# A change to a kernel

A Trainium2 kernel in raw Bass. Each change is traced through the code before it is run; then its result is given, and at the end why.

## The inputs

From the reference program:

~~~python
D_MODEL = 1024
BATCH = 1
SEQ = 128
DEPTH = 1
DEC_BATCH = 1
DEC_SEQ = 512
PAST_LEN = 128
GRID_W = 64
D_CONV = D_MODEL // 2
CONV_GROUPS = 8
CONV_WIDTH = 3
GLA_HEADS = 4
GLA_DV = (D_MODEL - D_CONV) // GLA_HEADS
GLA_DK = GLA_DV // 2
GLA_DK_TOT = GLA_HEADS * GLA_DK
GLA_DV_TOT = GLA_HEADS * GLA_DV
GLA_LOW_RANK = 16
GLA_TAU = 16.0
GLA_CHUNK = 64
N_EXPERTS = 16
EC_CAPACITY_FACTOR = 2
D_EXPERT = 1024
N_MOD = 6
EPS = 1e-6
SPLIT_SIZES = (D_CONV, D_CONV, D_CONV, GLA_DK_TOT, GLA_DK_TOT, GLA_DV_TOT, GLA_DV_TOT, 2 * GLA_LOW_RANK)
P_TOT = 3 * D_CONV + 2 * GLA_DK_TOT + 2 * GLA_DV_TOT + 2 * GLA_LOW_RANK
kernel_name = "hybrid_conv_gla_ec_moe_diffusion_step"
_drawn_inputs = setup_inputs
def setup_inputs(seed: int = 0) -> dict:
    key = jax.random.key(seed)
    ks = jax.random.split(key, 24)
    nrm = lambda k, shape, s: jax.random.normal(k, shape, jnp.float32) * s
    D = D_MODEL
    return {
        "x_prompt": nrm(ks[0], (BATCH, SEQ, D), 1.0),
        "x_sample": nrm(ks[1], (DEC_BATCH, DEC_SEQ, D), 1.0),
        "state_gla_fwd": nrm(ks[2], (DEC_BATCH, DEPTH, GLA_HEADS, GLA_DK, GLA_DV), 0.5),
        "state_gla_bwd": nrm(ks[3], (DEC_BATCH, DEPTH, GLA_HEADS, GLA_DK, GLA_DV), 0.5),
        "c": nrm(ks[4], (DEC_BATCH, D), 1.0),
        "c_ctx": nrm(ks[5], (D,), 1.0),
        "w_mod": nrm(ks[6], (DEPTH, D, N_MOD * D), 0.5 * D ** -0.5),
        "b_mod": nrm(ks[7], (DEPTH, N_MOD * D), 0.02),
        "g_norm1": 1.0 + nrm(ks[8], (DEPTH, D), 0.02),
        "g_norm2": 1.0 + nrm(ks[9], (DEPTH, D), 0.02),
        "w_in": nrm(ks[10], (DEPTH, D, P_TOT), D ** -0.5),
        "w_conv": nrm(ks[11], (DEPTH, CONV_WIDTH, D_CONV), CONV_WIDTH ** -0.5),
        "b_conv": nrm(ks[12], (DEPTH, D_CONV), 0.02),
        "w_a_up_f": nrm(ks[13], (DEPTH, GLA_LOW_RANK, GLA_DK_TOT), GLA_LOW_RANK ** -0.5),
        "b_a_f": 1.0 + nrm(ks[14], (DEPTH, GLA_DK_TOT), 0.5),
        "w_a_up_b": nrm(ks[15], (DEPTH, GLA_LOW_RANK, GLA_DK_TOT), GLA_LOW_RANK ** -0.5),
        "b_a_b": 1.0 + nrm(ks[16], (DEPTH, GLA_DK_TOT), 0.5),
        "g_gla_norm": 1.0 + nrm(ks[17], (DEPTH, GLA_HEADS, GLA_DV), 0.02),
        "w_out": nrm(ks[18], (DEPTH, D, D), D ** -0.5),
        "w_router": nrm(ks[19], (DEPTH, D, N_EXPERTS), D ** -0.5),
        "w_gate": nrm(ks[20], (DEPTH, N_EXPERTS, D, D_EXPERT), D ** -0.5),
        "w_up": nrm(ks[21], (DEPTH, N_EXPERTS, D, D_EXPERT), D ** -0.5),
        "w_down": nrm(ks[22], (DEPTH, N_EXPERTS, D_EXPERT, D), D_EXPERT ** -0.5),
        "g_final": 1.0 + nrm(ks[23], (D,), 0.02),
    }
def setup_inputs(seed=0):
    import zlib
    import numpy as np
    out = dict(_drawn_inputs(seed))
    spreads = {}
    factors = {'state_gla_fwd': 8.0,
     'state_gla_bwd': 8.0,
     'g_norm2': 7.779,
     'b_conv': 8.0,
     'g_gla_norm': 8.0,
     'g_final': 2.898}
    for name, (base, spread) in spreads.items():
        noise = np.random.default_rng([zlib.crc32(name.encode()), seed]).standard_normal(out[name].shape)
        drawn = base * np.exp(spread * noise) if base else spread * noise
        out[name] = __import__('jax').numpy.asarray(drawn.astype(out[name].dtype))
    for name, factor in factors.items():
        out[name] = (out[name] * factor).astype(out[name].dtype)
    return out
~~~

## The kernel

This version passes the check below. Parts that the changes do not touch are left out, as marked.

~~~python
from contextlib import ExitStack
import concourse.bass as bass
from concourse import mybir
F32 = mybir.dt.float32
F32R = mybir.dt.float32r
U32 = mybir.dt.uint32
I32 = mybir.dt.int32
ALU = mybir.AluOpType
ACT = mybir.ActivationFunctionType
AX = mybir.AxisListType
P = 128
D = 1024
KC = D // P
T_LAT, T_CTX = 512, 128
T = T_LAT + T_CTX
NT = T // P
HALF = T // 2
GRID_W = 64
CH = D // 2 // P
H, DK, DV = 4, 64, 128
C = 64
NCH, NCH_LAT = T // C, T_LAT // C
LR = 16
TAU = 16.0
E = 16
CAP_L, CAP_C = 2 * T_LAT // E, 2 * T_CTX // E
SLOTS = CAP_L + CAP_C
# ... lines 28 to 30 left out
R_BMOD, R_G1, R_G2, R_C, R_CONV, R_BCONV, R_GLA, R_BA = 0, 48, 56, 64, 80, 92, 96, 100
R_ALL = 104
WORK = 16512
RING_SLOTS = 8
SLOT = 4 * D * 4
RING = 229368 // 32 * 32 - RING_SLOTS * SLOT
A_X = WORK
A_CONST = A_X + 20480
A_G2B = A_CONST + 3680
# ... lines 40 to 58 stand in the diff
B_GC = B_G + 2048
B_AT = B_GC + 2048
B_ATC = B_AT + 2048
B_Y = B_ATC + 1024
# ... lines 63 to 75 stand in the diff
    jobs += ["att0", "att1", "mod4", "mod5", "modT4", "mod6", "modT5", "mod7", "modT6", "mod8", "modT7", "mod9",
# ... lines 77 to 82 left out
JOBS = first_phase_jobs()
# ... lines 84 to 89 stand in the diff
          w_a_up_f, b_a_f, w_a_up_b, b_a_b, g_gla_norm, w_out, w_router, w_gate, w_up, w_down, g_final,
          y_prompt, y_sample, new_f, new_b):
    ctx = ExitStack()
    with ctx:
        def at(name, offset, shape, dt=F32):
            return nc.alloc_sbuf_tensor_at(name, shape, dt, offset=offset)
        def sem(name):
            return ctx.enter_context(nc.semaphore(name))
# ... lines 98 to 107 left out
        ident = small("ident", [P, P])
# ... lines 109 to 120 left out
        logits = small("logits", [P, NT, E])
# ... lines 122 to 128 stand in the diff
        qd = at("qd", R_QD, [P, H, T])
# ... lines 130 to 157 stand in the diff
        act_l = at("act_l", B_G, [P, 512])
# ... lines 159 to 163 left out
        y_hi = at("y_hi", B_YH, [P, 2, 2, 512], F32R)
# ... lines 165 to 171 stand in the diff
        topv_c = at("topv_c", RTK + 3584, [E, P])
        topi_l = at("topi_l", RTK + 4096, [E, P], U32)
        topi_c = at("topi_c", RTK + 4608, [E, P], U32)
        selr = at("selr", RTK + 5120, [E, 5, P])
        hn = nc.dram_tensor("hn", [T, D], F32, kind="Internal").ap()
        square_out = at("square_out", RING, [P, 2, D])
# ... lines 178 to 184 stand in the diff
            smax_ready probs_ready probsT_ready selr_ready idx_ready state_out fin_state dve_chain act_chain
            pool_chain gu_used dl_done d_used xTp_done xT_lat xT_ctx xT_zero gul_done silu_lat silu_ctx act_l_ready
            act_c_ready aTp_l aTp_c aT_ready aTc_ready y_read yhi_ready ylo_ready oh_ready sc_done sc_added
# ... lines 188 to 194 stand in the diff
         exp_ready, smax_ready, probs_ready, probsT_ready, selr_ready, idx_ready, state_out, fin_state, dve_chain,
         act_chain, pool_chain, gu_used, dl_done, d_used, xTp_done, xT_lat, xT_ctx, xT_zero, gul_done, silu_lat, silu_ctx,
         act_l_ready, act_c_ready, aTp_l, aTp_c, aT_ready, aTc_ready, y_read, yhi_ready, ylo_ready, oh_ready,
# ... lines 198 to 204 stand in the diff
        read_by = {"prm": [(param_ready, 1)], "alow": [(alow_ready, 1)], "pT": [(probsT_ready, 1)]}
# ... lines 206 to 208 left out
        for t in range(NT):
# ... lines 210 to 213 left out
            read_by[f"oT{t}"] = [(yb_ready, t + 1)]
# ... lines 215 to 221 stand in the diff
            read_by[f"ks{h}"] = [(ksT_ready, h + 1)]
            read_by[f"og{h}"] = [(og_act, h + 1)]
# ... lines 224 to 234 left out
        def tile(t):
            return slice(t * P, (t + 1) * P)
        def claim(pe, name):
            n = job(name)
            if n >= 4:
                for signal, value in read_by[JOBS[n - 4]]:
                    pe.wait_ge(signal, value)
            return pairs[n % 4]
        def result(eng, name):
            eng.wait_ge(job_done, job(name) + 1)
            return pairs[job(name) % 4]
        def halves(ap):
            return ap.rearrange("p (s n) -> p s n", s=2)[:, :, 0:HALF]
        def split(ap):
            return ap.rearrange("p (s n) -> p s n", s=2)
# ... lines 250 to 266 left out
        @block.sync
# ... lines 268 to 302 stand in the diff
            sp.dma_start(new_b[0, 0].rearrange("h d v -> d h v"), final_state[DK:P, :, :]).then_inc(state_out, 16)
            def load_expert(e, k):
                for u in range(6):
# ... lines 306 to 308 left out
                    if n >= RING_SLOTS:
                        if u < 2:
                            sp.wait_ge(d_used, 2 * e - 3 + u)
                        else:
# ... lines 313 to 323 stand in the diff
                        w[0, bass.ds(e, 1), rows, :].rearrange("o r n -> (o r) n")
                    sp.dma_start(ring[n % RING_SLOTS][:, :, :], src.rearrange("(k p) n -> p k n", p=P)
                                 ).then_inc(w_full[n % RING_SLOTS], 16)
            body_loop(sp, load_expert)
            sp.dma_start(gfin[:, :], g_final.partition_broadcast(P)).then_inc(gfin_in, 16)
            sp.wait_ge(fin_out, 16 * NT)
        @block.gpsimd
        def _(pool):
            g = nc.gpsimd
            steps = [0]
            def link(ins):
                steps[0] += 1
                ins.then_inc(pool_chain, 1)
                pool.wait_ge(pool_chain, steps[0])
            g.memset(silu_c[:, :, :], 0.0).then_inc(silu_zero, 1)
            g.memset(eps_col[:, :], EPS)
            g.memset(one_col[:, :], 1.0)
            link(g.memset(ident[:, :], 0.0))
# ... lines 342 to 348 stand in the diff
            pool.wait_ge(mask_ready, 2)
            link(g.memset(keep_f[:, :], 1.0))
            link(g.affine_select(out=keep_f[:, :], in_=keep_f[:, :], compare_op=ALU.is_ge, fill=0.0, base=0,
                                 pattern=[[1, P]], channel_multiplier=-1))
            g.memset(keep_f[0:C, C:P], 0.0).then_inc(mask_ready, 1)
            pool.wait_ge(mask_ready, 3)
            link(g.memset(keep_b[:, :], 1.0))
            link(g.affine_select(out=keep_b[:, :], in_=keep_b[:, :], compare_op=ALU.is_ge, fill=0.0, base=0,
# ... lines 357 to 362 stand in the diff
            g.iota(iota_f[:, :], pattern=[[1, 512]], base=0, channel_multiplier=0,
                   allow_small_or_imprecise_dtypes=True).then_inc(iota_ready, 1)
            pool.wait_ge(hn_out[0], 48)
            pool.wait_ge(hn_out[1], 32)
            for e in range(E):
                if e >= 2:
                    pool.wait_ge(xTp_done, e - 1)
                g.indirect_dma_start(xs[:, e % 2, :], None, hn[:, :],
# ... lines 371 to 373 left out
        def _(act):
            a = nc.scalar
            steps = [0]
            def link(ins):
                steps[0] += 1
                ins.then_inc(act_chain, 1)
                act.wait_ge(act_chain, steps[0])
            for r0, src in (
# ... lines 382 to 398 stand in the diff
                         param[:, R_C:R_C + 2 * KC].rearrange("p (v k) -> p v k", v=2), ACT.Silu
                         ).then_inc(silu_ready, 1)
            def mod_row(u):
                pp = result(act, f"mod{u}")
                if u >= 2:
                    act.wait_ge(job_done, job(f"modT{u - 2}") + 1)
                a.activation(mod_rows[:, u % 2, :], pp[:, 0:512], ACT.Copy).then_inc(modrow_ready, 1)
            def square_sum(t):
# ... lines 407 to 413 stand in the diff
                    act.wait_ge(ss_ready, t - 1)
# ... lines 415 to 433 stand in the diff
                if h:
                    act.wait_ge(ks_ready, h)
                a.activation(split(work_b[:, :]), halves(pp), ACT.Abs, bias=param[:, R_BA + h:R_BA + h + 1]
                             ).then_inc(abs_ready, 1)
                act.wait_ge(abs_ready, h + 1)
                link(a.activation(work_b[:, :], work_b[:, :], ACT.Exp, scale=-1.0))
                a.activation(work_b[:, :], work_b[:, :], ACT.Ln, bias=one_col[:, 0:1]).then_inc(softplus_ready, 1)
                act.wait_ge(cum_ready, 2 * (h + 1))
                a.activation(work_a[:, :], work_b[:, :], ACT.Exp, scale=1.0 / TAU).then_inc(exp_b_ready, 1)
                a.activation(work_d[:, :], work_b[:, :], ACT.Exp, scale=-1.0 / TAU).then_inc(exp_mb_ready, 1)
                a.activation(dec[0:DK, h, :], work_b[0:DK, C - 1:T:C], ACT.Exp, scale=1.0 / TAU)
                a.activation(dec[DK:P, h, :], work_b[DK:P, 0:T:C], ACT.Exp, scale=1.0 / TAU).then_inc(dec_ready, 1)
                act.wait_ge(diff_ready, h + 1)
                a.activation(work_a[:, :], work_a[:, :], ACT.Exp, scale=1.0 / TAU).then_inc(exp_d_ready, 1)
            def ks_turn(h):
# ... lines 449 to 477 stand in the diff
                a.activation(split(og_sb[:, j, :]), halves(pp), ACT.Silu).then_inc(og_act, 1)
            for n in KV_ORDER:
# ... lines 480 to 482 left out
                src = pp[:, 0:512].rearrange("p (h n) -> p h n", h=H)
# ... lines 484 to 559 left out
            for t in range(NT):
                act.wait_ge(fin_ready, t + 1)
                dst = y_sample[0, tile(t), :] if t < NT - 1 else y_prompt[0]
                act.dma_start(dst, x_sb[:, t, :]).then_inc(fin_out, 16)
        @block.vector
        def _(dve):
            v = nc.vector
            steps = [0]
            def link(ins):
                steps[0] += 1
                ins.then_inc(dve_chain, 1)
                dve.wait_ge(dve_chain, steps[0])
# ... lines 572 to 584 left out
            def modulation(u):
                pp = result(dve, f"modT{u}")
                src = pp[:, 0:512].rearrange("p (j g r) -> p j r g", j=4, g=4)[:, :, 0:2, :]
                cols = slice(4 * u, 4 * u + 4)
# ... lines 589 to 593 left out
            def scales(dst, chunk, g_row, u):
                dve.wait_ge(mod_ready, u)
                v.scalar_tensor_tensor(out=dst[:, :, :], in0=mod[:, chunk:chunk + KC, :], scalar=1.0,
                                       in1=param[:, g_row:g_row + KC].unsqueeze(2).to_broadcast([P, KC, 2]),
                                       op0=ALU.add, op1=ALU.mult).then_inc(scale_ready, 1)
# ... lines 599 to 603 left out
            normalise(1)
# ... lines 605 to 610 stand in the diff
                pp = result(dve, f"xT{t}")
                for k in range(KC // 2, KC):
                    ins = v.tensor_scalar(hT[:, k, tile(t)], pp[:, k * P:(k + 1) * P],
                                          scale1[:, k, vec(t):vec(t) + 1], mod[:, k, vec(t):vec(t) + 1],
                                          ALU.mult, ALU.add)
# ... lines 616 to 631 stand in the diff
                                ALU.add, ALU.min).then_inc(min_ready, 1)
                dve.wait_ge(min_ready, h + 1)
                dve.wait_ge(softplus_ready, h + 1)
                link(v.tensor_tensor(work_a[:, :], work_a[:, :], work_b[:, :], ALU.subtract))
                v.tensor_tensor_scan(work_b[0:DK, :], scan_mask[0:DK, :], work_a[0:DK, :], 0.0,
                                     ALU.mult, ALU.add).then_inc(cum_ready, 1)
# ... lines 638 to 646 stand in the diff
                                work_b[0:DK, C - 1:T:C].unsqueeze(2).to_broadcast([DK, NCH, C]),
                                chunks(work_b[0:DK, :]), ALU.subtract)
# ... lines 649 to 674 stand in the diff
                for lo, hi, width in ((0, T_LAT, GRID_W), (T_LAT, T, T_CTX)):
                    y = yT[:, j, lo:hi].rearrange("p (r w) -> p r w", w=width)
# ... lines 677 to 679 left out
                    ins = v.scalar_tensor_tensor(out=y[:, :, :width - 1], in0=x[:, :, 1:], scalar=w2,
# ... lines 681 to 689 stand in the diff
                                ).then_inc(og_ready, 1)
            dve.wait_ge(job_done, job("og3") + 1)
            v.memset(states[0:DK, NCH_LAT, :, :], 0.0).then_inc(state_step, 1)
            v.memset(states[DK:P, NCH - 1, :, :], 0.0).then_inc(state_step, 1)
            def state(n, d):
                rows = slice(0, DK) if d == 0 else slice(DK, P)
                m = n + 1 if d == 0 else n - 1
                last = (n == NCH - 1 and d == 0) or (n == NCH_LAT and d == 1)
                dst = final_state[rows] if last else states[rows, m]
# ... lines 699 to 720 left out
            def att_mask(t):
                pp = result(dve, f"att{t}")
                if t >= 2:
                    dve.wait_ge(job_done, job(f"o{t - 2}") + 1)
                for d, keep in enumerate((keep_f, keep_b)):
                    v.copy_predicated(att_sb[:, t % 2, d, :, :],
# ... lines 727 to 732 stand in the diff
                modulation(u)
            scales(scale2, 4 * KC, R_G2, 10)
            heads = lambda ap: ap.rearrange("p (h n) -> p h n", h=H)
            def head_norm(t):
                dve.wait_ge(o_sq, t + 1)
                v.tensor_reduce(hrms[:, 0, :], heads(norm_sq[:, :]), AX.X, ALU.add).then_inc(o_sum, 1)
# ... lines 739 to 829 left out
            src = pp[:, 0:4 * E].rearrange("p (q n two) -> p q n two", q=4, two=2)
            dst = pair_cols[:, :, :].rearrange("p (q o) n -> p q o n", o=2)
# ... lines 832 to 838 left out
            def tokens(e, k):
                dve.wait_ge(xT_lat, e + 1)
                src = pairs[2][:, :].rearrange("p (b n) -> p b n", b=2)[:, :, 0:4 * SLOTS].rearrange(
                    "p b (k s) -> p b k s", s=SLOTS)[:, :, :, CAP_L:SLOTS]
                dst = xT[:, k % 2, :, CAP_L:SLOTS].rearrange("p (b k) s -> p b k s", b=2)
# ... lines 844 to 847 left out
            def add_back(base, n):
                t, half = n // 2, n % 2
                cols = slice(half * 512, (half + 1) * 512)
# ... lines 851 to 909 left out
            for t in range(NT):
# ... lines 911 to 914 left out
                v.scalar_tensor_tensor(out=x_sb[:, t, :], in0=x_sb[:, t, :], scalar=rms[:, 5, t:t + 1],
                                       in1=gfin[:, :], op0=ALU.mult, op1=ALU.mult).then_inc(fin_ready, 1)
        @block.tensor
        def _(pe):
# ... lines 919 to 927 stand in the diff
            done = [0]
            def end(ins, name):
                assert JOBS[done[0]] == name, (JOBS[done[0]], name)
                done[0] += 1
                ins.then_inc(job_done, 1)
            def turn_params():
                pe.wait_ge(prm_in, 160)
# ... lines 935 to 946 left out
            def mod_turn(u):
                pe.wait_ge(modrow_ready, u + 1)
                pp = claim(pe, f"modT{u}")
                for j in range(4):
                    ins = turn(pp[:, tile(j)], mod_rows[:, u % 2, tile(j)], ident[:, :])
                end(ins, f"modT{u}")
            def turn_rows(name, ready, t):
                pe.wait_ge(xr_ready, ready)
                pp = claim(pe, name)
# ... lines 956 to 988 stand in the diff
            mod_products(1)
# ... lines 990 to 1023 stand in the diff
                    turn_ks(3)
            pe.wait_ge(ksT_ready, H)
# ... lines 1026 to 1146 left out
            def scatter(base, n):
                t, half = n // 2, n % 2
                kind = vec(t)
# ... lines 1150 to 1156 left out
            def weights(e, k, u):
                n = 6 * k + u
                slot = n % RING_SLOTS
# ... lines 1160 to 1269 left out
~~~

## The check

Each version is built for the chip and then run in the instruction-level simulator with its race detector on. The run must end, and the outputs must be finite and agree with the reference within bounds. A version can fail by a data race, a semaphore race, a deadlock, NaN or inf, wrong values, a read of memory that it has not written, or a refusal by the build. The simulator fills memory that was never written with NaN and refuses most reads of bytes that still belong to an earlier tile.

## Change 1, to the kernel above

~~~diff
--- before.py
+++ after.py
@@ -40,19 +40,19 @@
 A_GFIN = A_G2B + 8192
 A_P2 = A_GFIN + 4096
 R_HT = RING
-R_U = R_HT + 20480
+R_HLO = R_HT + 20480
+R_U = R_HLO + 20480
 R_QD = R_U + 10240
 R_KD = R_QD + 10240
 R_KST = R_KD + 10240
-R_V = R_KST + 10240
-R_ATT = R_V + 10240
-R_FIN = R_ATT + 8192
-P1_SLOT0 = 5
+R_V = RING + 7 * SLOT
+R_FIN = R_V + 10240
+R_ALOW = R_FIN + 2048
+P1_SLOTS = (5, 6, 4, 3)
 W_YT = A_P2
-W_QK = W_YT + 10240
-W_G1B = W_YT + 20480
-W_XR = W_G1B + 8192
-W_H2T1 = W_XR + 8192
+W_KS = W_YT + 10240
+W_HI = W_YT + 20480
+W_XR = W_HI + 16384
 B_XS = A_P2
 B_XT = B_XS + 8192
 B_G = B_XT + 6144
@@ -63,13 +63,13 @@
 B_YH = B_Y + 8192
 B_OH = B_YH + 8192
 B_IOTA = B_OH + 5120
-assert B_IOTA + 2048 <= RING and W_H2T1 + 4096 <= RING
+assert B_IOTA + 2048 <= RING and W_XR + 8192 <= RING
 def first_phase_jobs():
-    jobs = ["prm", "mod0", "mod1", "modT0", "mod2", "modT1", "mod3", "modT2", "modT3"]
-    jobs += [f"xT{t}" for t in range(NT)]
-    jobs += ["alow", "q0", "k0", "la0", "la1"]
+    jobs = ["prm", "mod0", "mod1", "modT0", "mod2", "modT1", "modT2", "xT0", "xT1", "mod3", "modT3"]
+    jobs += [f"xT{t}" for t in range(2, NT)]
+    jobs += ["q0", "q1", "alow", "k0", "k1", "la0", "la1"]
     jobs += [f"v{t}" for t in range(NT)]
-    jobs += ["ks0", "ks1", "q1", "k1", "la2", "la3"]
+    jobs += ["la2", "la3", "ks0", "ks1"]
     jobs += [f"xc{j}" for j in range(CH)] + ["ks2", "ks3"]
     jobs += [f"xv{j}" for j in range(CH)] + [f"xb{j}" for j in range(CH)] + [f"og{j}" for j in range(H)]
     jobs += [f"kv{n}" for n in KV_ORDER]
@@ -84,6 +84,12 @@
 UNITS = (["mod0", "mod1", "mod2", "mod3", "qk", "v", "xc", "xv", "xb", "og"]
          + [f"mod{u}" for u in range(4, 10)] + ["wo0", "wo1", "mod10", "mod11"])
 IN_COLS = {"xb": 0, "xc": 512, "xv": 1024, "qk": 1536, "v": 2048, "og": 2560}
+SPLITS = [(name, j) for name in ("qk", "v", "xc", "xv", "xb", "og") for j in range(4)]
+CHUNK_JOBS = {"qk": ("q0", "q1", "k0", "k1"), "v": ("v4",) * 4,
+              **{name: tuple(f"{name}{j}" for j in range(4)) for name in ("xc", "xv", "xb", "og")}}
+def unit_place(n):
+    last = n - (len(UNITS) - 2)
+    return (n % 2, n // 2) if last < 0 else (2 + last, 0)
 def job(name):
     return JOBS.index(name)
 def build(nc, x_prompt, x_sample, s_fwd, s_bwd, c, c_ctx, w_mod, b_mod, g_norm1, g_norm2, w_in, w_conv, b_conv,
@@ -122,7 +128,9 @@
         w_router_sb = small("w_router_sb", [P, KC, E])
         gate2b = at("gate2b", A_G2B, [P, 2, D])
         gfin = at("gfin", A_GFIN, [P, D])
-        hT = at("hT", R_HT, [P, KC, T])
+        hT = at("hT", R_HLO, [P, KC, T])
+        hT_lo = at("hT_lo", R_HLO, [P, KC, T], F32R)
+        hT_hi = at("hT_hi", R_HT, [P, KC, T], F32R)
         states = at("states", R_HT, [P, NCH, H, DV])
         u_sb = at("u_sb", R_U, [P, CH, T])
         og_sb = at("og_sb", R_U, [P, H, T])
@@ -130,28 +138,30 @@
         kd = at("kd", R_KD, [P, H, T])
         ksT = at("ksT", R_KST, [P, NT, H, P])
         v_sb = at("v_sb", R_V, [P, NT, H * DV])
-        att_sb = at("att_sb", R_ATT, [P, 2, 2, H, P])
+        att_sb = at("att_sb", W_HI + 8192, [P, 2, 2, H, P])
+        w_hi = at("w_hi", W_HI, [P, KC, 512], F32R)
         final_state = at("final_state", R_FIN, [P, H, DV])
-        p1w = [at(f"p1w{i}", RING + (P1_SLOT0 + i) * SLOT, [P, KC, 512]) for i in range(3)]
+        p1w = [at(f"p1w{i}", RING + slot * SLOT, [P, KC, 512]) for i, slot in enumerate(P1_SLOTS)]
+        w_lo = [at(f"w_lo{i}", RING + P1_SLOTS[i] * SLOT, [P, KC, 512], F32R) for i in range(2)]
         yT = at("yT", W_YT, [P, KC, T])
-        qk_rep = at("qk_rep", W_QK, [P, 2, 2, T])
-        gate1b = at("gate1b", W_G1B, [P, 2, D])
-        work_d = at("work_d", W_G1B, [P, T])
-        scan_mask = at("scan_mask", W_G1B + 2560, [P, T])
-        a_lowT = at("a_lowT", W_G1B + 5120, [P, T])
+        ks_row = at("ks_row", W_KS, [P, 2, T])
+        scan_mask = at("scan_mask", W_KS + 5120, [P, T])
+        work_d = at("work_d", W_KS + 7680, [P, T])
+        gate1b = at("gate1b", W_HI, [P, 2, D])
+        a_lowT = at("a_lowT", R_ALOW, [P, T])
         xr = at("xr", W_XR, [P, 2, D])
-        work_a = at("work_a", W_H2T1, [P, T])
-        norm_r = at("norm_r", W_H2T1, [P, H * P])
-        keep_f = at("keep_f", W_H2T1 + 2560, [P, P])
-        keep_b = at("keep_b", W_H2T1 + 3072, [P, P])
-        param_rows = at("param_rows", W_H2T1 + 3584, [R_ALL, P])
-        w_tail = at("w_tail", A_GFIN, [P, KC, 2 * LR])
-        work_b = at("work_b", A_GFIN + 1024, [P, T])
-        silu_c = at("silu_c", A_G2B + 6144 , [P, KC, 32])
+        work_a = at("work_a", W_XR, [P, T])
+        work_b = at("work_b", W_XR + 2560, [P, T])
+        norm_r = at("norm_r", W_XR, [P, H * P])
+        norm_sq = at("norm_sq", W_XR + 2048, [P, H * P])
         w_decay = at("w_decay", A_G2B, [P, H, P])
         mod_rows = at("mod_rows", A_G2B + 2048, [P, 2, 512])
-        norm_sq = at("norm_sq", A_GFIN + 1024, [P, H * P])
-        h2T = [at("h2T_0", A_GFIN, [P, KC, P]), at("h2T_1", W_H2T1, [P, KC, P])]
+        silu_c = at("silu_c", A_G2B + 6144, [P, KC, 32])
+        keep_f = at("keep_f", A_G2B + 7168, [P, P])
+        keep_b = at("keep_b", A_G2B + 7680, [P, P])
+        w_tail = at("w_tail", A_GFIN, [P, KC, 2 * LR])
+        param_rows = at("param_rows", A_GFIN + 1024, [R_ALL, P])
+        h2T = [at("h2T_0", A_GFIN, [P, KC, P]), at("h2T_1", W_HI + 8192, [P, KC, P])]
         ring = [at(f"ring{i}", RING + i * SLOT, [P, 4, D]) for i in range(RING_SLOTS)]
         xs = at("xs", B_XS, [SLOTS, 2, D])
         xT = at("xT", B_XT, [P, 2, KC, 96])
@@ -165,7 +175,7 @@
         oh_l = at("oh_l", B_OH, [P, 2, 512], F32R)
         oh_c = at("oh_c", B_OH + 4096, [P, 2, P], F32R)
         iota_f = at("iota_f", B_IOTA, [P, 512])
-        RTK = RING + (P1_SLOT0 + 2) * SLOT
+        RTK = RING + 7 * SLOT
         probs = at("probs", RTK, [P, NT, E])
         probsT = at("probsT", RTK + 512, [E, T])
         topv_l = at("topv_l", RTK + 3072, [E, P])
@@ -178,7 +188,7 @@
         pairs = [ctx.enter_context(nc.psum_tensor(f"pair{i}", [P, 2 * 512], F32)) for i in range(4)]
         names = """job_done prm_in tail_in st_in p1_used const_ready mask_ready param_ready silu_ready o_sum o_mean o_root
             silu_zero decay_zero modrow_ready mod_sum mod_ready scale_ready ss_ready mean_ready root_ready
-            xr_ready hT_low hT_high alow_ready qk_first qk_second abs_ready min_ready softplus_ready cum_ready
+            xr_ready hT_low hT_high hT_hi_ready hT_ready whi_ready wlo_ready alow_ready qk_first qk_second abs_ready min_ready softplus_ready cum_ready
             exp_b_ready exp_mb_ready dec_ready diff_ready exp_d_ready ks_ready ksT_ready v_sb_ready xc_ready
             u_ready conv_mid conv_ready ya_ready og_act og_ready kv_ready state_step att_ready o_sq o_norm
             yb_ready g1_ready g2_ready wo_read x2_ready h2_low h2_high lg_ready exp_ready
@@ -188,7 +198,7 @@
             fss_ready fmean_ready froot_ready gfin_in fin_ready fin_out iota_ready""".split()
         (job_done, prm_in, tail_in, st_in, p1_used, const_ready, mask_ready, param_ready, silu_ready, o_sum, o_mean, o_root,
          silu_zero, decay_zero, modrow_ready, mod_sum, mod_ready, scale_ready, ss_ready, mean_ready, root_ready,
-         xr_ready, hT_low, hT_high, alow_ready, qk_first, qk_second, abs_ready, min_ready, softplus_ready, cum_ready,
+         xr_ready, hT_low, hT_high, hT_hi_ready, hT_ready, whi_ready, wlo_ready, alow_ready, qk_first, qk_second, abs_ready, min_ready, softplus_ready, cum_ready,
          exp_b_ready, exp_mb_ready, dec_ready, diff_ready, exp_d_ready, ks_ready, ksT_ready, v_sb_ready, xc_ready,
          u_ready, conv_mid, conv_ready, ya_ready, og_act, og_ready, kv_ready, state_step, att_ready, o_sq,
          o_norm, yb_ready, g1_ready, g2_ready, wo_read, x2_ready, h2_low, h2_high, lg_ready,
@@ -198,7 +208,7 @@
          sc_done, sc_added, fss_ready, fmean_ready, froot_ready, gfin_in, fin_ready, fin_out,
          iota_ready) = [sem(n) for n in names]
         x_in = [sem(f"x_in{t}") for t in range(NT)]
-        p1_full = [sem(f"p1_full{i}") for i in range(3)]
+        p1_full = [sem(f"p1_full{i}") for i in range(4)]
         w_full = [sem(f"w_full{i}") for i in range(RING_SLOTS)]
         xs_full = [sem(f"xs_full{i}") for i in range(2)]
         hn_out = [sem(f"hn_out{i}") for i in range(2)]
@@ -215,7 +225,7 @@
             read_by[f"wo{t}"] = [(wo_read, t + 1)]
             read_by[f"x2T{t}"] = [(h2_low, t + 1), (h2_high, t + 1)]
             read_by[f"lg{t}"] = [(lg_ready, t + 1)]
-        for i, n in enumerate(("q0", "k0", "q1", "k1")):
+        for i, n in enumerate(("q0", "q1", "k0", "k1")):
             read_by[n] = [(qk_first, i + 1), (qk_second, i + 1)]
         for h in range(H):
             read_by[f"la{h}"] = [(abs_ready, h + 1), (min_ready, h + 1)]
@@ -268,35 +278,43 @@
         def _(sp):
             def load_unit(n):
                 name = UNITS[n]
-                if n >= 3:
-                    sp.wait_ge(p1_used, n - 2)
+                place, turns = unit_place(n)
+                if turns:
+                    sp.wait_ge(p1_used, n - 1)
                 if name.startswith("mod"):
                     src = w_mod[0, :, 512 * int(name[3:]):512 * (int(name[3:]) + 1)]
                 elif name.startswith("wo"):
                     src = w_out[0, :, 512 * int(name[2:]):512 * (int(name[2:]) + 1)]
                 else:
                     src = w_in[0, :, IN_COLS[name]:IN_COLS[name] + 512]
-                sp.dma_start(p1w[n % 3][:, :, :], src.rearrange("(k p) n -> p k n", p=P)).then_inc(p1_full[n % 3], 16)
+                sp.dma_start(p1w[place][:, :, :], src.rearrange("(k p) n -> p k n", p=P)).then_inc(p1_full[place], 16)
+            sp.dma_start(param_rows[R_C:R_C + KC, :], c[0].rearrange("(r p) -> r p", p=P)).then_inc(prm_in, 16)
+            sp.dma_start(param_rows[R_C + KC:R_C + 2 * KC, :], c_ctx.rearrange("(r p) -> r p", p=P)).then_inc(prm_in, 16)
+            sp.dma_start(param_rows[R_GLA:R_GLA + H, :], g_gla_norm[0]).then_inc(prm_in, 16)
+            sp.dma_start(param_rows[R_BA:R_BA + H, 0:DK], b_a_f[0].rearrange("(h d) -> h d", d=DK)).then_inc(prm_in, 16)
+            sp.dma_start(param_rows[R_BA:R_BA + H, DK:P], b_a_b[0].rearrange("(h d) -> h d", d=DK)).then_inc(prm_in, 16)
             load_unit(0)
-            load_unit(1)
             for t in range(NT):
                 src = x_sample[0, tile(t), :] if t < NT - 1 else x_prompt[0]
                 sp.dma_start(x_sb[:, t, :], src).then_inc(x_in[t], 16)
-            load_unit(2)
+            for n in range(1, 4):
+                load_unit(n)
             sp.dma_start(w_tail[:, :, :], w_in[0, :, P_TOT - 2 * LR:].rearrange("(k p) n -> p k n", p=P)
                          ).then_inc(tail_in, 16)
+            load_unit(4)
+            sp.wait_ge(decay_zero, 1)
+            for r in range(0, P, 2 * LR):
+                sp.dma_start(w_decay[r:r + LR, :, 0:DK], w_a_up_f[0].rearrange("r (h d) -> r h d", d=DK)
+                             ).then_inc(tail_in, 16)
+                sp.dma_start(w_decay[r + LR:r + 2 * LR, :, DK:P], w_a_up_b[0].rearrange("r (h d) -> r h d", d=DK)
+                             ).then_inc(tail_in, 16)
             sp.dma_start(w_router_sb[:, :, :], w_router[0].rearrange("(k p) n -> p k n", p=P)).then_inc(tail_in, 16)
-            load_unit(3)
-            sp.wait_ge(decay_zero, 1)
-            sp.dma_start(w_decay[0:LR, :, 0:DK], w_a_up_f[0].rearrange("r (h d) -> r h d", d=DK)).then_inc(tail_in, 16)
-            sp.dma_start(w_decay[LR:2 * LR, :, DK:P], w_a_up_b[0].rearrange("r (h d) -> r h d", d=DK)
-                         ).then_inc(tail_in, 16)
-            for n in range(4, 13):
+            for n in range(5, 12):
                 load_unit(n)
             sp.wait_ge(job_done, job("og3") + 1)
             sp.dma_start(states[0:DK, 0, :, :], s_fwd[0, 0].rearrange("h d v -> d h v")).then_inc(st_in, 16)
             sp.dma_start(states[DK:P, NCH_LAT - 1, :, :], s_bwd[0, 0].rearrange("h d v -> d h v")).then_inc(st_in, 16)
-            for n in range(13, len(UNITS) - 1):
+            for n in range(12, len(UNITS) - 2):
                 load_unit(n)
             sp.wait_ge(fin_state, 1)
             sp.dma_start(new_f[0, 0].rearrange("h d v -> d h v"), final_state[0:DK, :, :]).then_inc(state_out, 16)
@@ -313,11 +331,12 @@
                             sp.wait_ge(gu_used, 2 * e - 1 + (u - 2) // 2)
                     elif n == 0:
                         sp.wait_ge(yb_ready, NT)
+                        load_unit(len(UNITS) - 2)
+                        load_unit(len(UNITS) - 1)
+                    elif n == P1_SLOTS[3]:
+                        sp.wait_ge(p1_used, len(UNITS))
+                    elif n == 7:
                         sp.wait_ge(state_out, 32)
-                    elif n == P1_SLOT0:
-                        load_unit(len(UNITS) - 1)
-                        sp.wait_ge(p1_used, len(UNITS))
-                    elif n == P1_SLOT0 + 2:
                         sp.wait_ge(idx_ready, 2)
                     rows = slice(half * 512, (half + 1) * 512)
                     src = w[0, e, rows, :] if isinstance(e, int) else \
@@ -342,7 +361,6 @@
             g.affine_select(out=ident[:, :], in_=ident[:, :], compare_op=ALU.not_equal, fill=1.0, base=0,
                             pattern=[[-1, P]], channel_multiplier=1).then_inc(const_ready, 1)
             g.memset(w_decay[:, :, :], 0.0).then_inc(decay_zero, 1)
-            g.memset(a_lowT[:, :], 0.0).then_inc(decay_zero, 1)
             link(g.memset(scan_mask[:, :], 1.0))
             g.memset(scan_mask[0:DK, 0:T:C], 0.0).then_inc(mask_ready, 1)
             g.memset(scan_mask[DK:P, C - 1:T:C], 0.0).then_inc(mask_ready, 1)
@@ -357,6 +375,7 @@
                                  pattern=[[-1, P]], channel_multiplier=1))
             g.memset(keep_b[C:P, 0:C], 0.0).then_inc(mask_ready, 1)
             pool.wait_ge(mask_ready, 4)
+            pool.wait_ge(job_done, job("og3") + 1)
             g.memset(att_sb[:, :, :, :, :], 0.0).then_inc(mask_ready, 1)
             pool.wait_ge(mask_ready, 5)
             pool.wait_ge(idx_ready, 2)
@@ -382,17 +401,10 @@
                 (R_BMOD, b_mod[0].rearrange("(r p) -> r p", p=P)),
                 (R_G1, g_norm1[0].rearrange("(r p) -> r p", p=P)),
                 (R_G2, g_norm2[0].rearrange("(r p) -> r p", p=P)),
-                (R_C, c[0].rearrange("(r p) -> r p", p=P)),
-                (R_C + KC, c_ctx.rearrange("(r p) -> r p", p=P)),
                 (R_CONV, w_conv[0].rearrange("w (r p) -> (w r) p", p=P)),
                 (R_BCONV, b_conv[0].rearrange("(r p) -> r p", p=P)),
-                (R_GLA, g_gla_norm[0]),
             ):
                 act.dma_start(param_rows[r0:r0 + src.shape[0], :], src).then_inc(prm_in, 16)
-            act.dma_start(param_rows[R_BA:R_BA + H, 0:DK], b_a_f[0].rearrange("(h d) -> h d", d=DK)
-                          ).then_inc(prm_in, 16)
-            act.dma_start(param_rows[R_BA:R_BA + H, DK:P], b_a_b[0].rearrange("(h d) -> h d", d=DK)
-                          ).then_inc(prm_in, 16)
             act.wait_ge(param_ready, 1)
             act.wait_ge(silu_zero, 1)
             a.activation(silu_c[:, :, 0:2].rearrange("p k v -> p v k"),
@@ -407,7 +419,6 @@
                 a.activation(xr[:, t % 2, :], x_sb[:, t, :], ACT.Square, accum_out=rms[:, 0, t:t + 1]
                              ).then_inc(ss_ready, 1)
             mod_row(0)
-            mod_row(1)
             for t in range(NT):
                 act.wait_ge(x_in[t], 16)
                 if t >= 2:
@@ -415,19 +426,37 @@
                 square_sum(t)
             act.wait_ge(mean_ready, 1)
             a.activation(rms[:, 2, :], rms[:, 1, :], ACT.Sqrt).then_inc(root_ready, 1)
-            for u in range(2, 4):
+            for u in range(1, 4):
                 mod_row(u)
+            def split_hi(name, j):
+                n = UNITS.index(name)
+                place, turns = unit_place(n)
+                act.wait_ge(p1_full[place], 16 * (turns + 1))
+                if name != "qk":
+                    act.wait_ge(job_done, job(CHUNK_JOBS[UNITS[n - 1]][j]) + 1)
+                a.activation(w_hi[:, :, tile(j)], p1w[place][:, :, tile(j)], ACT.Copy).then_inc(whi_ready, 1)
             act.wait_ge(scale_ready, 1)
-            for t in range(NT):
+            def tokens_low(t):
                 pp = result(act, f"xT{t}")
                 for k in range(KC // 2):
                     ins = a.activation(hT[:, k, tile(t)], pp[:, k * P:(k + 1) * P], ACT.Identity,
                                        bias=mod[:, k, vec(t):vec(t) + 1], scale=scale1[:, k, vec(t):vec(t) + 1])
                 ins.then_inc(hT_low, 1)
-            def q_k(name, kind):
+            def tokens_hi(t):
+                act.wait_ge(hT_low, t + 1)
+                act.wait_ge(hT_high, t + 1)
+                a.activation(hT_hi[:, :, tile(t)], hT[:, :, tile(t)], ACT.Copy).then_inc(hT_hi_ready, 1)
+            for t in range(NT):
+                tokens_low(t)
+                tokens_hi(t)
+                if t == 2:
+                    split_hi("qk", 0)
+            for j in range(1, 4):
+                split_hi("qk", j)
+            def q_k(name, dst):
                 pp = result(act, name)
                 for d in range(2):
-                    ins = a.activation(split(qk_rep[d * DK:(d + 1) * DK, kind, 0, :]), halves(pp[0:DK, :]), ACT.Copy)
+                    ins = a.activation(split(dst[d * DK:(d + 1) * DK, 2 * int(name[1]), :]), halves(pp[0:DK, :]), ACT.Copy)
                 ins.then_inc(qk_first, 1)
             def decay(h):
                 pp = result(act, f"la{h}")
@@ -449,29 +478,43 @@
                 pp = result(act, f"ks{h}")
                 a.activation(ksT[:, :, h, :], pp[:, 0:T].rearrange("p (t n) -> p t n", n=P), ACT.Copy
                              ).then_inc(ksT_ready, 1)
-            q_k("q0", 0)
-            q_k("k0", 1)
-            decay(0)
-            decay(1)
-            for t in range(NT):
+            def values(t):
                 pp = result(act, f"v{t}")
                 a.activation(v_sb[:, t, :], pp[:, 0:512], ACT.Copy).then_inc(v_sb_ready, 1)
+            def conv_input(j):
+                pp = result(act, f"xc{j}")
+                a.activation(split(u_sb[:, j, :]), halves(pp), ACT.Copy).then_inc(xc_ready, 1)
+            for j, (name, dst) in enumerate((("q0", qd), ("q1", qd), ("k0", kd), ("k1", kd))):
+                q_k(name, dst)
+                split_hi("v", j)
+            decay(0)
+            values(0)
+            values(1)
+            decay(1)
+            for t in range(2, NT):
+                values(t)
+            for j in range(3):
+                split_hi("xc", j)
             ks_turn(0)
             ks_turn(1)
-            q_k("q1", 0)
-            q_k("k1", 1)
             decay(2)
+            split_hi("xc", 3)
+            conv_input(0)
+            split_hi("xv", 0)
             decay(3)
-            for j in range(CH):
-                pp = result(act, f"xc{j}")
-                a.activation(split(u_sb[:, j, :]), halves(pp), ACT.Copy).then_inc(xc_ready, 1)
+            for j in range(1, CH):
+                conv_input(j)
+                split_hi("xv", j)
             ks_turn(2)
             ks_turn(3)
             for j in range(CH):
+                split_hi("xb", j)
                 act.wait_ge(u_ready, j + 1)
                 a.activation(yT[:, j, :], u_sb[:, j, :], ACT.Identity,
                              scale=param[:, R_CONV + CH + j:R_CONV + CH + j + 1],
                              bias=param[:, R_BCONV + j:R_BCONV + j + 1]).then_inc(conv_mid, 1)
+            for j in range(H):
+                split_hi("og", j)
             act.wait_ge(conv_ready, CH)
             for j in range(H):
                 pp = result(act, f"og{j}")
@@ -605,6 +648,14 @@
             dve.wait_ge(param_ready, 1)
             for u in range(4):
                 modulation(u)
+            splits = [0]
+            def split_lo(name, j):
+                assert SPLITS[splits[0]] == (name, j)
+                splits[0] += 1
+                place = unit_place(UNITS.index(name))[0]
+                dve.wait_ge(whi_ready, splits[0])
+                v.tensor_tensor(w_lo[place][:, :, tile(j)], p1w[place][:, :, tile(j)],
+                                w_hi[:, :, tile(j)].bitcast(F32), ALU.subtract).then_inc(wlo_ready, 1)
             scales(scale1, KC, R_G1, 4)
             dve.wait_ge(scale_ready, 1)
             for t in range(NT):
@@ -616,16 +667,19 @@
                 ins.then_inc(hT_high, 1)
                 if t + 2 < NT:
                     normalise(t + 2)
-            pp = result(dve, "alow")
-            dve.wait_ge(decay_zero, 2)
-            v.tensor_copy(split(a_lowT[0:2 * LR, :]), halves(pp[0:2 * LR, :])).then_inc(alow_ready, 1)
-            def q_k(name, kind):
+                dve.wait_ge(hT_hi_ready, t + 1)
+                v.tensor_tensor(hT_lo[:, :, tile(t)], hT[:, :, tile(t)], hT_hi[:, :, tile(t)].bitcast(F32),
+                                ALU.subtract).then_inc(hT_ready, 1)
+                if t == 2:
+                    split_lo("qk", 0)
+            for j in range(1, 4):
+                split_lo("qk", j)
+            def q_k(name, dst):
                 pp = result(dve, name)
                 for d in range(2):
-                    ins = v.tensor_copy(split(qk_rep[d * DK:(d + 1) * DK, kind, 1, :]), halves(pp[DK:P, :]))
+                    ins = v.tensor_copy(split(dst[d * DK:(d + 1) * DK, 2 * int(name[1]) + 1, :]), halves(pp[DK:P, :]))
                 ins.then_inc(qk_second, 1)
             def decay(h):
-                hh = h % 2
                 pp = result(dve, f"la{h}")
                 dve.wait_ge(abs_ready, h + 1)
                 v.tensor_scalar(split(work_a[:, :]), halves(pp), param[:, R_BA + h:R_BA + h + 1], 0.0,
@@ -638,9 +692,9 @@
                 v.tensor_tensor_scan(work_b[DK:P, ::-1], scan_mask[DK:P, ::-1], work_a[DK:P, ::-1], 0.0,
                                      ALU.mult, ALU.add).then_inc(cum_ready, 1)
                 dve.wait_ge(exp_b_ready, h + 1)
-                dve.wait_ge(qk_first, 2 * (h // 2) + 2)
-                dve.wait_ge(qk_second, 2 * (h // 2) + 2)
-                link(v.scalar_tensor_tensor(out=qd[:, h, :], in0=qk_rep[:, 0, hh, :], scalar=float(DK) ** -0.5,
+                dve.wait_ge(qk_first, 4)
+                dve.wait_ge(qk_second, 4)
+                link(v.scalar_tensor_tensor(out=qd[:, h, :], in0=qd[:, h, :], scalar=float(DK) ** -0.5,
                                             in1=work_a[:, :], op0=ALU.mult, op1=ALU.mult))
                 chunks = lambda ap: ap.rearrange("p (n c) -> p n c", c=C)
                 v.tensor_tensor(chunks(work_a[0:DK, :]),
@@ -649,26 +703,39 @@
                 v.tensor_tensor(chunks(work_a[DK:P, :]),
                                 work_b[DK:P, 0:T:C].unsqueeze(2).to_broadcast([DK, NCH, C]),
                                 chunks(work_b[DK:P, :]), ALU.subtract).then_inc(diff_ready, 1)
+                if h >= 2:
+                    dve.wait_ge(job_done, job(f"ks{h - 2}") + 1)
+                dve.wait_ge(exp_d_ready, h + 1)
+                v.tensor_tensor(ks_row[:, h % 2, :], kd[:, h, :], work_a[:, :], ALU.mult)
                 dve.wait_ge(exp_mb_ready, h + 1)
-                v.tensor_tensor(kd[:, h, :], qk_rep[:, 1, hh, :], work_d[:, :], ALU.mult)
-                dve.wait_ge(exp_d_ready, h + 1)
-                v.tensor_tensor(qk_rep[:, 1, hh, :], qk_rep[:, 1, hh, :], work_a[:, :], ALU.mult
-                                ).then_inc(ks_ready, 1)
-            q_k("q0", 0)
-            q_k("k0", 1)
-            dve.wait_ge(mask_ready, 5)
+                v.tensor_tensor(kd[:, h, :], kd[:, h, :], work_d[:, :], ALU.mult).then_inc(ks_ready, 1)
+            q_k("q0", qd)
+            split_lo("v", 0)
+            q_k("q1", qd)
+            split_lo("v", 1)
+            pp = result(dve, "alow")
+            v.tensor_copy(split(a_lowT[:, :]), halves(pp)).then_inc(alow_ready, 1)
+            q_k("k0", kd)
+            split_lo("v", 2)
+            q_k("k1", kd)
+            split_lo("v", 3)
+            dve.wait_ge(mask_ready, 4)
             decay(0)
             decay(1)
-            q_k("q1", 0)
-            q_k("k1", 1)
+            for j in range(3):
+                split_lo("xc", j)
             decay(2)
+            split_lo("xc", 3)
+            split_lo("xv", 0)
             decay(3)
-            for j in range(CH):
+            for j in range(1, CH):
+                split_lo("xv", j)
+            def gated_input(j):
                 pp = result(dve, f"xv{j}")
                 dve.wait_ge(xc_ready, j + 1)
                 v.tensor_tensor(split(u_sb[:, j, :]), split(u_sb[:, j, :]), halves(pp), ALU.mult
                                 ).then_inc(u_ready, 1)
-            for j in range(CH):
+            def side_taps(j):
                 dve.wait_ge(conv_mid, j + 1)
                 w0 = param[:, R_CONV + j:R_CONV + j + 1]
                 w2 = param[:, R_CONV + 2 * CH + j:R_CONV + 2 * CH + j + 1]
@@ -681,9 +748,16 @@
                                                  in1=y[:, :, :width - 1], op0=ALU.mult, op1=ALU.add)
                 ins.then_inc(conv_ready, 1)
             for j in range(CH):
+                gated_input(j)
+                split_lo("xb", j)
+                if j:
+                    side_taps(j - 1)
+            side_taps(CH - 1)
+            for j in range(CH):
                 pp = result(dve, f"xb{j}")
                 dve.wait_ge(conv_ready, j + 1)
                 v.tensor_tensor(split(yT[:, j, :]), split(yT[:, j, :]), halves(pp), ALU.mult).then_inc(ya_ready, 1)
+                split_lo("og", j)
             for j in range(H):
                 dve.wait_ge(og_act, j + 1)
                 v.tensor_scalar(og_sb[:, j, :], og_sb[:, j, :], param[:, R_GLA + j:R_GLA + j + 1], None, ALU.mult
@@ -727,6 +801,7 @@
                                       keep[:, :].bitcast(I32).unsqueeze(1).to_broadcast([P, H, P]),
                                       pp[:, d * 512:(d + 1) * 512].rearrange("p (h n) -> p h n", h=H)
                                       ).then_inc(att_ready, 1)
+            dve.wait_ge(mask_ready, 5)
             att_mask(0)
             att_mask(1)
             for u in range(4, 10):
@@ -919,9 +994,9 @@
             mm, turn = nc.tensor.matmul, nc.tensor.transpose
             units_used = [0]
             def unit_wait(name):
-                n = UNITS.index(name)
-                pe.wait_ge(p1_full[n % 3], 16 * (n // 3 + 1))
-                return p1w[n % 3]
+                place, turns = unit_place(UNITS.index(name))
+                pe.wait_ge(p1_full[place], 16 * (turns + 1))
+                return p1w[place]
             def use_signal():
                 pe.wait_ge(job_done, done[0])
                 pe.sem_inc(p1_used, 1)
@@ -956,33 +1031,56 @@
                 for k in range(KC):
                     ins = turn(pp[:, tile(k)], xr[:, t % 2, tile(k)], ident[:, :])
                 end(ins, name)
-            def project(name, w, cols):
+            def passes(w_hi_part, w_lo_part, tokens_hi_part, tokens_lo_part):
+                return ((w_hi_part, tokens_hi_part), (w_hi_part, tokens_lo_part), (w_lo_part, tokens_hi_part))
+            def project(name, unit, j):
+                pe.wait_ge(wlo_ready, SPLITS.index((unit, j)) + 1)
+                lo = w_lo[unit_place(UNITS.index(unit))[0]]
                 pp = claim(pe, name)
-                m = cols.stop - cols.start
                 for s in range(2):
+                    pe.wait_ge(hT_ready, 3 if s == 0 else NT)
+                    tok = slice(s * HALF, (s + 1) * HALF)
                     for k in range(KC):
-                        ins = mm(pp[0:m, s * 512:s * 512 + HALF], w[:, k, cols], hT[:, k, s * HALF:(s + 1) * HALF],
-                                 start=k == 0, stop=k == KC - 1)
+                        for i, (w, h) in enumerate(passes(w_hi[:, k, tile(j)], lo[:, k, tile(j)],
+                                                          hT_hi[:, k, tok], hT_lo[:, k, tok])):
+                            ins = mm(pp[:, s * 512:s * 512 + HALF], w, h, start=k == 0 and i == 0,
+                                     stop=k == KC - 1 and i == 2)
                 end(ins, name)
+            def low_rank():
+                pe.wait_ge(tail_in, 16)
+                pp = claim(pe, "alow")
+                for s in range(2):
+                    tok = slice(s * HALF, (s + 1) * HALF)
+                    for k in range(KC):
+                        g = 32 * (k % 4)
+                        for i, h in enumerate((hT_hi, hT_lo)):
+                            ins = mm(pp[g:g + 32, s * 512:s * 512 + HALF], w_tail[:, k, :],
+                                     h[:, k, tok].bitcast(F32), start=k < 4 and i == 0, stop=k >= 4 and i == 1)
+                end(ins, "alow")
             def log_decay(h):
                 pe.wait_ge(alow_ready, 1)
-                pe.wait_ge(tail_in, 64)
+                pe.wait_ge(tail_in, 144)
                 pp = claim(pe, f"la{h}")
                 for s in range(2):
                     ins = mm(pp[:, s * 512:s * 512 + HALF], w_decay[:, h, :], a_lowT[:, s * HALF:(s + 1) * HALF],
                              start=True, stop=True)
                 end(ins, f"la{h}")
             def values(t):
-                w = unit_wait("v")
+                lo = w_lo[unit_place(UNITS.index("v"))[0]]
                 pp = claim(pe, f"v{t}")
-                for k in range(KC):
-                    ins = mm(pp[:, 0:512], hT[:, k, tile(t)], w[:, k, :], start=k == 0, stop=k == KC - 1)
+                for s in range(2):
+                    pe.wait_ge(wlo_ready, SPLITS.index(("v", 2 * s + 1)) + 1)
+                    cols = slice(256 * s, 256 * s + 256)
+                    for k in range(KC):
+                        for i, (w, h) in enumerate(passes(w_hi[:, k, cols], lo[:, k, cols],
+                                                          hT_hi[:, k, tile(t)], hT_lo[:, k, tile(t)])):
+                            ins = mm(pp[:, cols], h, w, start=k == 0 and i == 0, stop=k == KC - 1 and i == 2)
                 end(ins, f"v{t}")
             def turn_ks(h):
                 pe.wait_ge(ks_ready, h + 1)
                 pp = claim(pe, f"ks{h}")
                 for t in range(NT):
-                    ins = turn(pp[:, tile(t)], qk_rep[:, 1, h % 2, tile(t)], ident[:, :])
+                    ins = turn(pp[:, tile(t)], ks_row[:, h % 2, tile(t)], ident[:, :])
                 end(ins, f"ks{h}")
             turn_params()
             mod_products(0)
@@ -990,34 +1088,31 @@
             mod_turn(0)
             mod_products(2)
             mod_turn(1)
+            mod_turn(2)
+            turn_rows("xT0", 1, 0)
+            turn_rows("xT1", 2, 1)
             mod_products(3)
-            mod_turn(2)
             mod_turn(3)
-            for t in range(NT):
+            for t in range(2, NT):
                 turn_rows(f"xT{t}", t + 1, t)
-            pe.wait_ge(hT_low, NT)
-            pe.wait_ge(hT_high, NT)
-            pe.wait_ge(tail_in, 32)
-            project("alow", w_tail, slice(0, 2 * LR))
-            w = unit_wait("qk")
-            project("q0", w, tile(0))
-            project("k0", w, tile(2))
+            project("q0", "qk", 0)
+            project("q1", "qk", 1)
+            low_rank()
+            project("k0", "qk", 2)
+            project("k1", "qk", 3)
+            use_signal()
             log_decay(0)
             log_decay(1)
             for t in range(NT):
                 values(t)
-            turn_ks(0)
-            turn_ks(1)
-            project("q1", w, tile(1))
-            project("k1", w, tile(3))
-            use_signal()
             use_signal()
             log_decay(2)
             log_decay(3)
+            turn_ks(0)
+            turn_ks(1)
             for name in ("xc", "xv", "xb", "og"):
-                w = unit_wait(name)
                 for j in range(4):
-                    project(f"{name}{j}", w, tile(j))
+                    project(f"{name}{j}", name, j)
                 use_signal()
                 if name == "xc":
                     turn_ks(2)
~~~

### Trace

1. The diff, in order.
   - Layout: R_HLO is added, R_V, R_FIN and R_ALOW go to slot 7, P1_SLOTS is (5,6,4,3), and W_KS, W_HI and W_XR are re-cut.
   - Jobs are reordered. SPLITS, CHUNK_JOBS and `unit_place` are new.
   - Tiles: hT_lo/hT_hi, w_hi/w_lo, ks_row, and moved a_lowT, work_b, norm_sq, keep masks, param_rows, att_sb.
   - Semaphores: hT_hi_ready, hT_ready, whi_ready, wlo_ready, and a fourth p1_full.
   - SP: five parameter loads, eight w_decay loads, router load last, unit loads moved.
   - Pool: the a_lowT memset goes, and the att_sb memset waits for og3.
   - ACT and DVE: splits, q/k written straight into qd/kd, decay through ks_row.
   - PE: three-pass `project` and `values`, four-quadrant `low_rank`.

2. Space, in bytes. A_X=16512, A_CONST=36992, A_G2B=40672, A_GFIN=48864, A_P2=52960. W_KS=63200, W_HI=73440, W_XR=89824, ending at 98016. RING=229344-131072=98272, so 256 bytes remain. R_HT=98272, R_HLO=118752, R_U=139232, R_QD=149472, R_KD=159712, R_KST=169952, ending at 180192, where slot 5 starts. Slot 6 ends at 212960=R_V; R_FIN=223200, R_ALOW=225248, end 227808. The layout fits.

3. Do p1w[2] and p1w[3] destroy live tiles? Slot 4 covers 163808..180192 (kd, ksT), and slot 3 covers 147424..163808 (u/og, qd, kd). Only units 18 and 19 use them, issued after `sp.wait_ge(yb_ready, NT)`. Experts reach n=3 after `p1_used` 20 and n=7 after state_out and idx_ready. The overlap closes there.

4. Parameter count. Formerly ten ACT loads; now five on SP and five on ACT, so 160 is still the complete sum. Unit n waits for p1_used n-1, which says unit n-2 is used. Unit 4 (qk) is place 0, turn 2, needing p1_full[0]=48; unit 17 is place 1, turn 8, needing 144. Both agree with the loads.

5. Could w_hi be overwritten while PE reads it? `split_hi("v", 0)` waits for q0, v chunk 3 for k1, every xc chunk for v4, and og chunk j for xb{j}. DVE's earlier read of w_hi precedes that job through wlo_ready. w_lo lies on p1w; DVE writes after whi_ready, and the next load waits for use_signal. No gap.

6. hT split. `tokens_hi` waits hT_low and hT_high t+1; DVE writes hT_lo in place after hT_hi_ready t+1. The first half reads tokens 0..319, tiles 0 to 2, under hT_ready 3; the second waits for 5. The F32R operands have ACT or DVE outputs in F32R as producers. `values` opens two groups one after another in one bank; the second `start` clears only bits of a finished group.

7. `low_rank`: k=0..3 write partitions 0, 32, 64, 96 with start, and k=4..7 finish them. The Trainium skill, PSUM page, gives the clear per bank and written quadrant, so the interleaved groups do not clear one another. All 128 rows of a_lowT are written by DVE, so the removed memset is not missed. w_decay repeats every 32 rows, so its K=128 product sums the four partials. Both operands are fp32 after the bitcast.

8. Early deadlock check, by job index: modT0 3, modT2 6, xT0 7, mod3 9, modT3 10, xT2 11. xT0 claims modT0's pair, read by modulation(0), after normalise(0) and (1). xT2 claims xT0, which needs scale_ready; modulation(3) needs modT3, already issued. Progress holds.

9. Middle: la0 19, v2 23, la2 26, ks0 28, xc0 30, xc1 31. v2 needs abs and min of la0. ACT decay(1) needs la1, before every v. xc1 claims la3; ACT meets conv_input(0) first, but xc0 claims only la2, already read by decay(2). xv0 splitting needs xc0. DVE reaches xc3 and xv0 splits before decay(3), while ACT posts both before its decay(3). It runs through.

10. End: ACT alternates xb splits with u_ready; DVE alternates gated_input, xb split and side_taps(j-1). xv2 claims ks2 and xb0 claims xv0. og0 claims xb0, released by ya_ready. No cycle appears.

11. Decay values. qd and kd hold both direction copies for heads 2i and 2i+1. ks_row reads kd before kd is multiplied by work_d. ks_row slot reuse waits for ks{h-2}. work_a is rewritten by ACT after diff_ready; work_b in the next head waits for ks_ready. The arithmetic equals the former one.

12. Region reuse. keep masks lie at A_G2B+7168..8192, inside gate2b, whose mod10/mod11 source follows attention. att_sb is zeroed after og3, and DVE waits for mask_ready 5. states covers exactly hT_hi and is set after og3. norm_r and norm_sq now share xr; the second normalisation's order against them is in omitted lines, so nothing is charged.

13. tail_in: w_tail gives 16, eight w_decay loads reach 144, router reaches 160. Can 144 be met early by the router, and who waits for 160? The Trainium skill's DMA page says increments of two in-flight DMAs may mix and issue order is not completion order. No printed PE wait reaches 160, and the former total was 64, so an unchanged older wait cannot demand 160. By itself this count does not prove the w_decay loads.

14. Step 13 weighed against the check: the accepted version already waits for tail_in 32 while two later w_decay loads on the same SP queue may be in flight, so that partial-count pattern was not refused. That does not establish how the checker orders data across one queue. PE takes p1_full from units 10 and later, issued after the router load on that queue, long before the router products. This leaves the doubt open rather than disproved.

15. Forecast: layout, claims, precision splits and values all trace clean. The riskiest new access is PE's read of w_router_sb, covered only by later p1_full waits on the same SP queue if completion there is taken in order. A data race is the main alternative; a pass is somewhat more likely.

Verdict before the run: it passes the check (chance of passing: 62 in 100).

### Result

The version failed with a data race.

~~~text
RaceCondition: Single-core race (core 0)
WRITE(iota_f_125) without proper synchronization with prior op READ(xr_92) that updates hn_out1 to 32, but this WRITE only waited on hn_out1 >= 16. The prior op is SDMA packets on HWDGE queue of Activation (qActDynamicHW) engines 0,1,2,3,4,5,6,7,8,9,10,11,12,13,14,15 (#8 on engine 0).
Prior Instruction I-834 : ACT DMACopy wait:S[xr_ready]>=9 out=[dt.float32@hn_set+393216:[[1024, 128], [1, 1024]]] in=[dt.float32@xr_92_set+1024:[[2048, 128], [1, 1024]]] queue=qActDynamicHW mode=Copy oob_is_err=True cce_op=AluOpType.bypass single_packet=False ant_dge_precooked=True  update:S[hn_out1]+=16
Current Instruction I-407 :  PL Iota wait:S[idx_ready]>=2 out=[dt.float32@iota_f_125_set:[[512, 128], [1, 512]]] pattern=[[1, 512]] base=0 channel_multiplier=0  update:S[iota_ready]++1
~~~

## Trying a fix

The change moved `xr` to `W_XR`, 89824..98016. `iota_f` stays at `B_IOTA` = 74464 + 8192 + 8192 + 5120 = 95968, so it ends at 98016, inside the second `xr` buffer, 93920..98016. Formerly `xr` ended at 89824. The message's prior op is the ACT DMA that stores that buffer to `hn` and takes `hn_out1` to 32. The Pool Iota waits only for `idx_ready`, which orders it after `hn_out1` 16; the last store may still be reading. A repair that leaves the addresses as they are must put the Iota after that store completes. Pool already waits for `hn_out` 48 and 32, two lines too late. `oh_l` and `oh_c`, 90848..95968, now lie on both `xr` buffers; their writes likely wait for `iota_ready`, so an Iota behind both waits covers them too.

~~~diff
--- before.py
+++ after.py
@@ -380,8 +380,8 @@
             pool.wait_ge(mask_ready, 5)
             pool.wait_ge(idx_ready, 2)
+            pool.wait_ge(hn_out[0], 48)
+            pool.wait_ge(hn_out[1], 32)
             g.iota(iota_f[:, :], pattern=[[1, 512]], base=0, channel_multiplier=0,
                    allow_small_or_imprecise_dtypes=True).then_inc(iota_ready, 1)
-            pool.wait_ge(hn_out[0], 48)
-            pool.wait_ge(hn_out[1], 32)
             for e in range(E):
                 if e >= 2:
~~~

The five stores to `hn` are three on `hn_out[0]` and two on `hn_out[1]`, so 48 and 32 are their full counts, and the Iota follows every store's read. Those stores do not need `iota_ready`, so no cycle arises, and no address or count changes. The remaining risk is a later overlap that this fault hid, such as a one-hot write in left-out lines that is not ordered by `iota_ready`, or wrong values from the three-pass products. Chance of passing: 80 in 100.

The patched version passed the check.

The run confirms that the Iota behind both waits passes; it was not run on a chip. The patch cures the fault and gives up the overlap of Iota with the last `hn` stores. Behind `pool.wait_ge(hn_out[1], 32)` alone, it would also be ordered, since `iota_f` lies only on the second `xr` buffer. That `oh_l` and `oh_c` wait for `iota_ready` is a guess at left-out lines. That the stores do not need `iota_ready` also rested on left-out lines; the run, which ended, bears it out.

## Why change 1 failed

The rule comes from the Trainium skill's DMA page: only the full completion count proves that a DMA has finished. Before the change the bytes were disjoint, so `iota_f` needed no `hn_out` wait. On a chip nothing orders the pair either. A late store would put iota values into `hn`, which the experts gather. How often that occurs was not measured.

The trace in hindsight. Step 12 went wrong. It opened "Region reuse" but looked at `xr` only for norm_r and norm_sq: "nothing is charged". Step 2 had computed both ends of the moved `xr`, yet no step compared the B_ buffers of the expert phase with it. B_IOTA follows from printed constants, and the printed Pool code showed iota ahead of both `hn_out` waits. The stores that read `xr` are in omitted lines, so this would have pointed to the race before the run, not proved it. Step 15 then called the layout clean and named the router load as the riskiest access, which carried the gap of step 12 into the forecast.

Step 13's doubt is separate. The patched version keeps `pe.wait_ge(tail_in, 144)` and the router load behind the w_decay loads, so the check accepted it. By itself the count does not prove the w_decay loads under the DMA page's rule, since the router increments are ordered neither after the wait nor after the increments that it counts.

Step 9 is true of the job order: la1 is job 20, before v0. ACT itself runs `values(0)` and `values(1)` before `decay(1)`, which makes no cycle, since v2 claims la0 and v3 claims la1.

To carry over. When a change moves a buffer that a DMA reads, list in bytes every later-phase buffer that now overlaps it, and check that each compute instruction that first writes one is ordered, directly or through another wait, after that DMA's full completion count.
